# Two layers of HGRN/retention mixing and expert-choice experts, then final norm

A Trainium2 kernel in Tile, and a series of changes to it. Each change is traced through the code, then its result is given.

The kernel runs two layers over 512 tokens of width 1024; each layer is a gated-recurrence and retention mixer followed by sixteen experts that each take 64 tokens. `norm1` multiplies transposed activations by the reciprocal norm and splits them into high and low F32R parts, and `proj` adds three products per weight block into four `pj` PSUM banks. Large SBUF buffers are 21 single-buffer slots handed out by `slot` and returned by `put`, while `pump` and `take` bring weights into them by DMA. Smaller work tiles come from the `t2` and `t4` rings, and PSUM is divided into four `pj` and four `pb` banks. Semaphores are generated from the tile accesses, a tile's slot or bank is reused only after all its accessors, and the body runs under `tc.manual_schedule()`.

## The inputs

The reference program's inputs, by name, type and shape:

~~~text
x: float32 [1, 512, 1024]
norm1_g: float32 [2, 1024]
w_in: float32 [2, 1024, 4608]
ret_norm_g: float32 [2, 512]
hgrn_norm_g: float32 [2, 512]
w_out: float32 [2, 1024, 1024]
lower_bounds: float32 [2, 512]
norm2_g: float32 [2, 1024]
w_router: float32 [2, 1024, 16]
w_gate: float32 [2, 16, 1024, 1024]
w_up: float32 [2, 16, 1024, 1024]
w_down: float32 [2, 16, 1024, 1024]
final_norm_g: float32 [1024]
~~~

## The kernel

This version passes the check below. Parts that the changes do not touch are left out, as marked.

~~~python
from collections import deque
from contextlib import ExitStack
import numpy as np
import concourse.bass as bass
import concourse.tile as tile
from concourse import mybir
F32 = mybir.dt.float32
F32R = mybir.dt.float32r
BF = mybir.dt.bfloat16
U8 = mybir.dt.uint8
AF = mybir.ActivationFunctionType
OP = mybir.AluOpType
P = 128
S = 512
D = 1024
NT = S // P
ND = D // P
NH = 4
DEPTH = 2
NE = 16
CAP = 64
EPS = 1e-6
LEVELS = (1, 2, 4, 8, 16, 32, 64)
N_SLOTS = 21
PIECES = ((0, 512), (512, 256), (768, 256))
def shape_constants():
# ... lines 27 to 38 left out
    lg = np.log1p(-(2.0 ** (-5.0 - np.arange(NH, dtype=np.float64))))[None, :, None]
    scale = P ** -0.5
    c["dec_in"] = (np.exp(lg * np.abs(i[None, None, :] - i[:, None, None])) * scale).astype(np.float32)
    row = np.stack([np.exp(lg[0] * (i[None] + 1)), np.exp(lg[0] * (P - i[None]))], 1)
    c["dec_q"] = np.broadcast_to(row.astype(np.float32), (P, NH, 2, P)).copy()
    col = np.stack([np.exp(lg[0] * (P - 1 - i[None])), np.exp(lg[0] * i[None])], 1) * scale
    c["dec_k"] = np.ascontiguousarray(col.astype(np.float32).transpose(2, 0, 1))
    i = np.arange(P)
    m = np.zeros((P, len(LEVELS), P), np.float32)
    for n, w in enumerate(LEVELS):
        m[:, n] = ((i[:, None] // (2 * w)) == (i[None, :] // (2 * w))) & ((i[:, None] // w) != (i[None, :] // w))
    c["lmask"] = m
# ... lines 51 to 53 left out
    c["slotcol"] = (np.arange(P) % CAP).astype(np.float32)[:, None].copy()
    return c
class Kernel:
    def __init__(self, ctx, tc, a, out, depth=DEPTH, dump=None):
        self.tc, self.nc, self.a, self.out = tc, tc.nc, a, out
        self.depth, self.dump = depth, dump or {}
        pool = lambda name, bufs, **k: ctx.enter_context(tc.tile_pool(name=name, bufs=bufs, **k))
        self.cp = pool("consts", 1)
# ... lines 62 to 70 left out
        self.layer = 0
        self.wq = deque()
        self.loaded = {}
    def slot(self, shape, dt=F32):
        if not self.free:
            raise MemoryError(f"no slot: {[t.name for _, t in self.owner.values()]} {list(self.loaded)}")
        i = self.free.popleft()
        self.n += 1
        t = self.sp.tile([P] + list(shape), dt, tag=f"s{i}", name=f"s{i}_{self.n}")
        self.owner[id(t)] = (i, t)
        return t
    def put(self, *tiles):
        for t in tiles:
            i, _ = self.owner.pop(id(t))
            self.free.append(i)
    def tmp2(self, dt=F32, shape=(512,)):
        self.n += 1
        return self.t2.tile([P] + list(shape), dt, tag="t2", name=f"t2_{self.n}")
    def tmp4(self, shape=(1024,), dt=F32):
        self.n += 1
        return self.t4.tile([P] + list(shape), dt, tag="t4", name=f"t4_{self.n}")
    def small(self, shape, dt=F32, tag=None, bufs=None):
        self.n += 1
        tag = tag or "sm" + "x".join(map(str, shape))
        return self.sm.tile([P] + list(shape), dt, tag=tag, name=f"sm_{self.n}", bufs=bufs)
    def pj(self):
        self.n += 1
        return self.ps.tile([P, 512], F32, tag="pj", name=f"pj_{self.n}", bufs=4)
    def pb(self):
        self.n += 1
        return self.ps.tile([P, 512], F32, tag="pb", name=f"pb_{self.n}", bufs=4)
    def plan(self):
        a = self.a
        for l in range(self.depth):
            for g in self.GROUPS:
                for j in range(2):
                    self.wq.append((("in", l, g, j), a["w_in"][l, j * 512:(j + 1) * 512, g * 512:(g + 1) * 512]
                                    .rearrange("(k p) c -> p k c", p=P), [4, 512]))
            for f in range(2):
                for j in range(2):
                    self.wq.append((("out", l, f, j), a["w_out"][l, j * 512:(j + 1) * 512, f * 512:(f + 1) * 512]
                                    .rearrange("(k p) c -> p k c", p=P), [4, 512]))
            for q in range(NE // 2):
                for j in range(4):
                    for nm in ("w_gate", "w_up"):
                        for e in (2 * q, 2 * q + 1):
                            self.wq.append(((nm, l, e, j), a[nm][l, e, j * 256:(j + 1) * 256, :]
                                            .rearrange("(k p) c -> p k c", p=P), [2, 1024]))
                if q < NE // 2 - 1:
                    for j in range(4):
                        for e in (2 * q, 2 * q + 1):
                            self.wq.append((("w_down", l, e, j), a["w_down"][l, e, j * 256:(j + 1) * 256, :]
                                            .rearrange("(k p) c -> p k c", p=P), [2, 1024]))
                else:
                    for i, (lo, n) in enumerate(PIECES):
                        m = 1024 // n
                        for j in range(ND // m):
                            self.wq.append((("w_down", l, i, j),
                                            [a["w_down"][l, e, j * m * P:(j + 1) * m * P, lo:lo + n]
                                             .rearrange("(k p) c -> p k c", p=P) for e in (2 * q, 2 * q + 1)],
                                            [2, m, n]))
    def pump(self, reserve=0, until=None, ahead=99, kinds=None):
        while self.wq and (kinds is None or self.wq[0][0][0] in kinds or until is not None) and ((len(self.free) > reserve and len(self.loaded) < ahead
                              and self.early() < self.EARLY) or until is not None):
            key, src, shape = self.wq.popleft()
            t = self.slot(shape)
            for i, part in enumerate(src if isinstance(src, list) else [src]):
                self.nc.sync.dma_start(t[:, i] if isinstance(src, list) else t, part)
            self.loaded[key] = t
            if key == until:
                return
    def early(self):
        return sum(1 for k in self.loaded if k[1] > self.layer)
    def take(self, key):
        if key not in self.loaded:
            self.pump(until=key)
        return self.loaded.pop(key)
    def consts(self):
        nc, a, cp = self.nc, self.a, self.cp
        self.rows = self.tmp2(shape=(P,))[:16]
        nc.sync.dma_start(self.rows, a["norm1_g"].rearrange("l (h p) -> (l h) p", p=P))
        self.ident = cp.tile([P, P], F32, name="ident")
        nc.sync.dma_start(self.ident, a["ident"])
        self.eps = cp.tile([P, 1], F32, name="eps")
        nc.vector.memset(self.eps, EPS)
        self.root()
        self.pick = cp.tile([P, 2, 32], F32, name="pick")
# ... lines 158 to 160 left out
    def norm_gain(self):
        nc = self.nc
        pt = self.pb()
        nc.tensor.transpose(pt[:, :16], self.rows, self.ident[:16, :16])
        self.cols1 = self.cp.tile([P, 16], F32, name="cols1")
        nc.vector.tensor_copy(self.cols1, pt[:, :16])
    def more_consts(self):
        nc, a, cp = self.nc, self.a, self.cp
        q = nc.gpsimd
        rows = self.tmp2(shape=(P,))[:40]
        r = 0
        for nm in ("ret_norm_g", "hgrn_norm_g", "lower_bounds", "norm2_g"):
            n = 16 if nm == "norm2_g" else 8
            q.dma_start(rows[r:r + n], a[nm].rearrange("l (h p) -> (l h) p", p=P))
            r += n
        pt = self.pb()
        nc.tensor.transpose(pt[:, :40], rows, self.ident[:40, :40])
        self.cols = cp.tile([P, 40], F32, name="cols")
        nc.vector.tensor_copy(self.cols, pt[:, :40])
        self.lmask = cp.tile([P, len(LEVELS), P], U8, name="lmask")
        lm = self.tmp4([len(LEVELS), P])
        q.dma_start(lm, a["lmask"])
        nc.gpsimd.tensor_copy(self.lmask, lm)
        for nm, shape in (("slots", [CAP]), ("slotcol", [1]), ("fold", [NE]), ("dec_k", [NH, 2])):
            t = cp.tile([P] + shape, F32, name=nm)
            setattr(self, nm, t)
            q.dma_start(t, a[nm])
        u = self.tmp2(shape=(P,))
        q.dma_start(u, a["upto"])
        self.upto, self.all = cp.tile([P, P], BF, name="upto"), cp.tile([P, P], BF, name="all")
        nc.gpsimd.tensor_copy(self.upto, u)
        nc.gpsimd.memset(self.all, 1.0)
        self.lower_bound()
    def lower_bound(self):
        nc, cp = self.nc, self.cp
        lb = cp.tile([P, 8, 4], F32, name="lbwork")
        l0, l1 = self.cols[:, 16:20], self.cols[:, 20:24]
        v = nc.vector
        v.tensor_tensor(lb[:, 0], l0, l1, op=OP.max)
        v.tensor_tensor(lb[:, 1], l0, lb[:, 0], op=OP.subtract)
        v.tensor_tensor(lb[:, 2], l1, lb[:, 0], op=OP.subtract)
        nc.scalar.activation(lb[:, 1:3], lb[:, 1:3], AF.Exp)
        v.tensor_tensor(lb[:, 3], lb[:, 1], lb[:, 2], op=OP.add)
        v.reciprocal(lb[:, 4], lb[:, 3])
        v.tensor_tensor(lb[:, 1], lb[:, 1], lb[:, 4], op=OP.mult)
        v.tensor_tensor(lb[:, 2], lb[:, 2], lb[:, 4], op=OP.mult)
        v.tensor_tensor(lb[:, 5], lb[:, 1], lb[:, 2], op=OP.add)
        v.tensor_tensor(lb[:, 6], lb[:, 5], lb[:, 1], op=OP.subtract)
        v.tensor_scalar(lb[:, 7], lb[:, 6], -1.0, 1.0, op0=OP.mult, op1=OP.add)
        self.lb, self.omlb = lb[:, 6], lb[:, 7]
    def view(self, t, off, dims):
        return bass.AP(tensor=t.tensor, offset=t.offset + off, ap=[list(t.ap[0])] + [list(d) for d in dims])
    def squares(self, tt, part, lo, n, engine):
        nc = self.nc
        hv, s = self.h[tt // 2][:, tt % 2, lo:lo + n], self.ss[:, part, tt:tt + 1]
        junk = self.tmp2(BF)[:, :n]
        if engine is nc.scalar:
            nc.scalar.activation(junk, hv, AF.Square, accum_out=s)
        else:
            nc.vector.scalar_tensor_tensor(junk, hv, 1.0, hv, op0=OP.mult, op1=OP.mult, accum_out=s)
    def new_squares(self):
        self.ss = self.small([3, NT], tag="ss", bufs=2)
    def root(self):
        self.nc.scalar.activation(self.small([1], tag="root", bufs=1), self.eps, AF.Sqrt)
    def rstd(self, a, b, out=None):
        nc, v = self.nc, self.nc.vector
        w = self.small([4, NT], tag="rstd")[:, :, a:b]
        out = w[:, 3] if out is None else out
        v.scalar_tensor_tensor(w[:, 0], self.ss[:, 0, a:b], D * EPS, self.ss[:, 1, a:b], op0=OP.add, op1=OP.add)
        nc.scalar.activation(w[:, 1], w[:, 0], AF.Sqrt, scale=1.0 / D)
        v.reciprocal(w[:, 1], w[:, 1])
        v.tensor_tensor(w[:, 2], w[:, 1], w[:, 1], op=OP.mult)
        v.scalar_tensor_tensor(w[:, 2], w[:, 2], -0.5 / D, w[:, 0], op0=OP.mult, op1=OP.mult)
        v.scalar_tensor_tensor(out, w[:, 2], 1.5, w[:, 1], op0=OP.add, op1=OP.mult)
        return out
    def load_h(self, src):
        self.h = [self.slot([2, D]) for _ in range(2)]
        for tt in range(NT):
            self.nc.sync.dma_start(self.h[tt // 2][:, tt % 2], src[:, tt])
    def begin(self, l):
        self.mix_layer, self.nsplit, self.parts, self.wo = l, 0, {}, {}
        self.mH, self.mL = [None] * 2, [None] * 2
        self.turned = {}
    def turn_in(self, ks, banks):
        for tt in range(NT):
            for k, pt in zip(ks, banks):
                self.nc.tensor.transpose(pt[:, tt * P:(tt + 1) * P], self.h[tt // 2][:, tt % 2, k * P:(k + 1) * P],
                                         self.ident)
        self.turned.update(zip(ks, banks))
    def gain1(self, k):
        return self.cols1[:, 8 * self.mix_layer + k:8 * self.mix_layer + k + 1]
    def evacuate_turned(self, k, x, engine):
        if engine is self.nc.scalar:
            engine.activation(x, self.turned[k], AF.Copy, scale=self.gain1(k))
        else:
            engine.tensor_scalar(x, self.turned[k], self.gain1(k), None, op0=OP.mult)
        self.turned[k] = (x,)
    def norm1(self, l):
        nc, v = self.nc, self.nc.vector
        if l == 0:
            self.begin(0)
            self.new_squares()
            self.norm_gain()
            banks = [self.pj() for _ in range(4)] + [self.pb() for _ in range(4)]
            self.turn_in(range(ND), banks)
            for tt in range(NT):
                self.squares(tt, 0, 0, 512, nc.scalar)
                self.squares(tt, 1, 512, 512, v)
        r = self.rstd(0, NT)
        if l == 0:
            self.evacuate_turned(4, self.tmp2(), nc.scalar)
        else:
            for t in self.h:
                nc.gpsimd.dma_start(self.hd[:, 2 * self.h.index(t):2 * self.h.index(t) + 2], t)
        self.put(*self.h)
        self.split(0)
        pr = self.pb()
        for tt in range(NT):
            nc.tensor.matmul(pr[:, tt * P:(tt + 1) * P], lhsT=r[:, tt:tt + 1].to_broadcast([P, P]), rhs=self.ident,
                             start=True, stop=True)
        rb = self.tmp2()
        nc.scalar.activation(rb, pr, AF.Copy)
        self.xH = [self.slot([4, S], F32R) for _ in range(2)]
        self.xL = [self.slot([4, S], F32R) for _ in range(2)]
        late = None
        for k in range(ND):
            H, L = self.xH[k // 4][:, k % 4], self.xL[k // 4][:, k % 4]
            t = self.turned.pop(k)
            if k % 2 == 0:
                pair = self.tmp4([2, S])
            x = pair[:, k % 2]
            if isinstance(t, tuple):
                v.tensor_tensor(x, t[0], rb, op=OP.mult)
            else:
                v.scalar_tensor_tensor(x, t, self.gain1(k), rb, op0=OP.mult, op1=OP.mult)
            nc.scalar.activation(H, x, AF.Copy)
            if late:
                v.tensor_tensor(*late, op=OP.subtract)
                late = None
            if k % 2:
                nc.gpsimd.tensor_tensor(L, x, H, op=OP.subtract)
            else:
                late = L, x, H
            if k in (1, 3):
                self.split(k // 2)
        if l > 0:
            self.put(self.xg)
    WAIT, RATE = 4, 0.7
    EARLY = 5
    BUDGET = (1.0, 1.0, 1.0, 1.0, 2.2, 1.2)
    GROUPS = (4, 5, 6, 7, 0, 1, 2, 3, 8)
    def split(self, upto):
        nc = self.nc
        while self.nsplit <= min(upto, 4 * len(self.GROUPS) - 1):
            i = self.nsplit
            self.nsplit += 1
            g, j, jj = self.GROUPS[i // 4], i % 4 // 2, i % 2
            if jj == 0:
                self.raw = self.take(("in", self.mix_layer, g, j))
            part = self.slot([2, 2, 512], F32R)
            wh, low = part[:, 0], part[:, 1]
            src = self.raw[:, 2 * jj:2 * jj + 2]
            nc.scalar.activation(wh, src, AF.Copy)
            e = nc.gpsimd if self.GROUPS[i // 4] in (7, 2) and i % 2 or i == 0 else nc.vector
            e.tensor_tensor(low, src, wh, op=OP.subtract)
            self.parts[i] = part
            if jj:
                self.put(self.raw)
    def proj(self, n, natural, evacuate):
        nc = self.nc
        pg = [self.pj() for _ in range(4)]
        for q in range(4):
            self.split(4 * n + q + 1)
            part = self.parts.pop(4 * n + q)
            wh, low = part[:, 0], part[:, 1]
            order = [(c, k2) for k2 in range(2) for c in range(4)] if q < 3 else [(c, k2) for c in range(4) for k2 in range(2)]
            for i, (c, k2) in enumerate(order):
                cs = slice(c * P, (c + 1) * P)
                k = 2 * q + k2
                H, L = wh[:, k2], low[:, k2]
                xh, xl = self.xH[k // 4][:, k % 4], self.xL[k // 4][:, k % 4]
                if natural:
                    ops = ((xh[:, cs], H), (xh[:, cs], L), (xl[:, cs], H))
                else:
                    ops = ((H[:, cs], xh), (L[:, cs], xh), (H[:, cs], xl))
                for m, (lhsT, rhs) in enumerate(ops):
                    nc.tensor.matmul(pg[c], lhsT=lhsT, rhs=rhs, start=(k == 0 and m == 0), stop=(k == ND - 1 and m == 2))
                if k == ND - 1:
                    evacuate(c, pg[c])
                if i == 7:
                    self.put(part)
                if i % 2:
                    yield
    def forget(self, l, d, c, ps):
        nc = self.nc
        F, K = self.F[c // 2][:, c % 2, d], self.K[c // 2][:, c % 2, d]
        nc.scalar.activation(F, ps, AF.Sigmoid)
        nc.scalar.activation(K, ps, AF.Sigmoid, scale=-1.0)
        if l > 0:
            lb, om = self.lb[:, c:c + 1], self.omlb[:, c:c + 1]
            nc.vector.tensor_scalar(F, F, om, lb, op0=OP.mult, op1=OP.add)
            nc.vector.tensor_scalar(K, K, om, None, op0=OP.mult)
    def silu_q(self, c, ps):
        nc = self.nc
        if c == 0:
            self.q = self.slot([NH, S])
        sg = self.tmp2()
        nc.scalar.activation(sg, ps, AF.Sigmoid)
        nc.vector.scalar_tensor_tensor(self.q[:, c], ps, P ** -0.5, sg, op0=OP.mult, op1=OP.mult)
    def copy_out(self, name, c, ps):
        if c == 0:
            setattr(self, name, self.slot([NT, 512]))
        self.nc.scalar.activation(getattr(self, name)[:, c], ps, AF.Copy)
    def gate_out(self, name, row, c, ps):
        nc = self.nc
        if c == 0:
            setattr(self, name, self.slot([NH, S]))
        sg = self.tmp2()
        nc.scalar.activation(sg, ps, AF.Sigmoid)
        nc.vector.scalar_tensor_tensor(getattr(self, name)[:, c], ps, self.cols[:, row + c:row + c + 1], sg,
                                       op0=OP.mult, op1=OP.mult)
    def rotate(self, name, c, ps):
        nc = self.nc
        if c == 0:
            setattr(self, name, self.slot([NH, S]))
        dst = getattr(self, name)[:, c]
        sw = self.tmp2()
        nc.scalar.activation(sw[0:64], ps[64:128], AF.Copy)
        nc.scalar.activation(sw[64:128], ps[0:64], AF.Copy)
        nc.vector.tensor_tensor(dst, ps, self.rope[:, 0], op=OP.mult)
        nc.gpsimd.tensor_tensor(sw, sw, self.rope[:, 1], op=OP.mult)
        nc.vector.tensor_tensor(dst, dst, sw, op=OP.add)
    def level_keys(self, kt, k0, m):
        kv = kt.rearrange("p (j two i) -> p j two i", two=2, i=m)
        for e in range(2):
            src = k0[:, 1 - e].rearrange("p (j two i) -> p j two i", two=2, i=m)[:, :, e]
            self.nc.scalar.activation(kv[:, :, e], src, AF.Copy)
        return kt
    def hgrn_pair(self, hp):
        nc, v = self.nc, self.nc.vector
        heads = (2 * hp, 2 * hp + 1)
        F, K = self.F[hp], self.K[hp]
        Q = self.slot([2, 2, S])
        AT, T, Tn, kd, kt, B = {}, {}, {}, {}, {}, {}
        for c in heads:
            hh = c % 2
            B[c] = self.slot([4, S])
            kd[c], AT[c], Tn[c] = B[c][:, 0], B[c][:, 2].rearrange("p (b t) -> p b t", b=NT), B[c][:, 3]
            v.tensor_tensor(kd[c], K[:, hh, 0], K[:, hh, 1], op=OP.add)
            v.tensor_tensor(Q[:, hh], F[:, hh], self.q[:, None, c].to_broadcast([P, 2, S]), op=OP.mult)
            kt[c] = self.level_keys(B[c][:, 1], K[:, hh], 1)
            T[c] = (F[:, hh], S)
            yield 1.75
        for c in heads:
            sc = self.pb().rearrange("p (b t) -> p b t", b=NT)
            for b in range(NT):
                bs = slice(b * P, (b + 1) * P)
                nc.tensor.matmul(sc[:, b], lhsT=kd[c][:, bs], rhs=self.q[:, c, bs], start=True, stop=True)
            v.tensor_tensor(AT[c], sc, self.ident[:, None, :].to_broadcast([P, NT, P]), op=OP.mult)
            yield 0.65
        for n, m in enumerate(LEVELS):
            J = S // (2 * m)
# ... lines 423 to 448 left out
        W = {}
# ... lines 450 to 487 left out
    def tile_outputs(self, W, val, c, AT, qb, qf):
        nc = self.nc
        po = self.pb()
        for b in range(NT):
            ops = [(val[:, b, c * P:(c + 1) * P], AT[:, b])]
            if b > 0:
                ops.append((W[3][:, b - 1], qf[:, (b - 1) * P:b * P]))
            if b < NT - 1:
                ops.append((W[2][:, b], qb[:, b * P:(b + 1) * P]))
            for i, (lhsT, rhs) in enumerate(ops):
                nc.tensor.matmul(po[:, b * P:(b + 1) * P], lhsT=lhsT, rhs=rhs, start=(i == 0), stop=(i == len(ops) - 1))
        return po
    def hgrn(self):
        for hp in range(2):
            yield from self.hgrn_pair(hp)
        self.put(self.q, self.v2)
    def head_rstd(self):
        nc = self.nc
        pn = self.pb()
        for c in range(NH):
            nc.tensor.matmul(pn[32 * c:32 * c + 32], lhsT=self.pick[:, 0], rhs=self.rsq[c], start=True, stop=c > 0)
        nc.tensor.matmul(pn[:32], lhsT=self.pick[:, 1], rhs=self.hsq, start=False, stop=True)
        self.rr = self.tmp2()
        nc.scalar.activation(self.rr, pn, AF.Sqrt, scale=1.0 / P, bias=self.eps)
        yield 1.0
        nc.vector.reciprocal(self.rr, self.rr)
        yield 3.3
    def row(self, r):
        pt = self.pb()
        g = 32 * (r // 32)
        self.nc.tensor.matmul(pt, lhsT=self.view(self.ident[g:g + 32], r, [[0, P]]), rhs=self.rr[g:g + 32], start=True,
                              stop=True)
        return pt
    def retention(self):
# ... lines 522 to 527 left out
        W, X, AT = {}, {}, {}
        def keys(c):
            sc, pk = self.pb().rearrange("p (b t) -> p b t", b=NT), self.pb().rearrange("p (b t) -> p b t", b=NT)
            X[c] = self.slot([4, 3, P])
            W[c], AT[c] = [X[c][:, i] for i in range(4)], self.tmp2(shape=(NT, P))
            for b in range(NT):
                bs = slice(b * P, (b + 1) * P)
                nc.tensor.transpose(pk[:, b], self.rk[:, c, bs], self.ident)
                nc.tensor.matmul(sc[:, b], lhsT=self.rk[:, c, bs], rhs=self.rq[:, c, bs], start=True, stop=True)
            for d in range(2):
                nc.scalar.activation(W[c][d], pk[:, 1 - d:4 - d], AF.Copy, scale=self.dec_k[:, c, 1 - d:2 - d])
            nc.vector.tensor_tensor(AT[c], sc, dec_in[:, c, None].to_broadcast([P, NT, P]), op=OP.mult)
        def states(c):
            g = float((1.0 - 2.0 ** (-5.0 - c)) ** P)
            self.states(W[c], self.rv, c, lambda d, b: g)
            q = self.rq[:, c].rearrange("p (b t) -> p b t", b=NT)
            for d in range(2):
                nc.gpsimd.tensor_tensor(W[c][d], q[:, d:d + 3], dec_q[:, c, 1 - d, None].to_broadcast([P, 3, P]),
                                        op=OP.mult)
        def out(c):
            zb, zf = (W[c][d].rearrange("p b t -> p (b t)") for d in range(2))
            po = self.tile_outputs(W[c], self.rv, c, AT[c], zb, zf)
            nc.scalar.activation(self.ro[:, c], po, AF.Copy)
            self.rsq[c] = AT[c].rearrange("p b t -> p (b t)")
            nc.scalar.activation(self.rsq[c], po, AF.Square)
            self.put(X[c])
# ... lines 554 to 585 left out
    def mix_out(self, row, c, ps):
# ... lines 587 to 594 left out
        for i in (c - 1, c) if c == NH - 1 else (c - 1,):
            if i >= 0:
                H, L = self.mH[1][:, i], self.mL[1][:, i]
# ... lines 598 to 612 left out
    def lead(self, gen, side=None, budget=0.0):
        credit = 0.0
        for _ in gen:
            self.pump(0, ahead=2, kinds=("in", "out"))
            credit += budget
            while side is not None and credit > 0.0:
                cost = next(side, None)
                if cost is None:
                    break
                credit -= cost
    def mixer(self, l):
# ... lines 624 to 635 left out
        self.hsq = self.t2.tile([P, S], F32, name=f"hsq{l}", tag="tn", bufs=1)
        hg = self.hgrn()
        B = self.BUDGET
# ... lines 639 to 645 left out
        def eighth():
            yield from self.retention()
            for _ in range(4):
                yield next(wo)
# ... lines 650 to 653 left out
        def ninth():
            yield from self.norms()
            yield from wo
# ... lines 657 to 664 left out
    def output(self, l):
# ... lines 666 to 670 left out
        rows = self.t2.tile([P, S], F32, tag="tn", name=f"rows{l}", bufs=1)
# ... lines 672 to 674 left out
        def step(credit):
            while work and next(work[0], True):
                work.popleft()
            while self.later and credit > 0.0:
                cost = next(self.later[0], None)
                if cost is None:
                    self.later.popleft()
                else:
                    credit -= cost
            return min(credit, 0.0)
        credit = 0.0
        for tt, f in ((0, 0), (1, 0), (0, 1), (1, 1), (2, 0), (2, 1), (3, 0), (3, 1)):
            ts, fs = slice(tt * P, (tt + 1) * P), slice(f * 512, (f + 1) * 512)
            po = self.pj()
            for k in range(ND):
                xh, xl = mH[k // 4][:, k % 4, ts], mL[k // 4][:, k % 4, ts]
                H, L = (w[:, k % 4] for w in self.wo[f, k // 4])
# ... lines 692 to 708 left out
    def turn(self, tt, f):
        nc = self.nc
        if f == 0:
            self.hT[tt] = self.tmp4([ND, P])
        pt = self.pb()
        for k in range(4):
            nc.tensor.transpose(pt[:, k * P:(k + 1) * P],
                                self.h[tt // 2][:, tt % 2, (4 * f + k) * P:(4 * f + k + 1) * P], self.ident)
        nc.scalar.activation(self.hT[tt][:, 4 * f:4 * f + 4], pt.rearrange("p (k t) -> p k t", k=4), AF.Copy)
        yield
    def router_weights(self, l):
        nc = self.nc
        self.g2 = self.cols[:, 24 + 8 * l:32 + 8 * l]
        raw = self.tmp2(shape=(ND, NE))
        nc.gpsimd.dma_start(raw, self.a["w_router"][l].rearrange("(k p) e -> p k e", p=P))
        self.wr = self.small([ND, 32], tag="wr", bufs=1)
        nc.gpsimd.memset(self.wr, 0.0)
        nc.gpsimd.tensor_tensor(self.wr[:, :, :NE], raw, self.g2[:, :, None].to_broadcast([P, ND, NE]), op=OP.mult)
    def affinity(self, tt):
# ... lines 728 to 762 left out
        elif tt == 2:
            self.later.append(self.largest(best[:, 1, :CAP], best[:, 0]))
    def largest(self, dst, src):
        v = self.nc.vector
        w = self.tmp2()[:NE, :src.shape[1]]
        for i in range(CAP // 8):
            m8 = dst[:, 8 * i:8 * i + 8]
            v.max(m8, src)
            if i < CAP // 8 - 1:
                v.match_replace(w, m8, src, -1.0)
            src = w
            yield 0.25 + src.shape[1] / 400
    def select(self, l):
        nc, v = self.nc, self.nc.vector
        best = self.best
        a, b = best[:, 1, :CAP], best[:, 0, :CAP]
        last = self.small([1], tag="last", bufs=1)[:NE]
        v.tensor_tensor(a, a, self.view(b, CAP - 1, [[-1, CAP]]), op=OP.max)
        v.tensor_reduce(last, a, axis=mybir.AxisListType.X, op=OP.min)
        pt = self.pb()[:, :NE]
        nc.tensor.transpose(pt, last.to_broadcast([NE, P]), self.ident[:NE, :NE])
        G = self.small([2, NT, NE], BF, tag="G", bufs=1)
        edge = pt[:, None, :].to_broadcast([P, NT, NE])
        v.tensor_tensor(G[:, 0], self.affN, edge, op=OP.is_gt)
        v.tensor_tensor(G[:, 1], self.affN, edge, op=OP.is_equal)
        c = self.small([3, 2, NE], BF, tag="c", bufs=1)
        v.tensor_tensor(c[:, 0], G[:, :, 0], G[:, :, 1], op=OP.add)
        v.tensor_tensor(c[:, 1], c[:, 0], G[:, :, 2], op=OP.add)
        v.tensor_tensor(c[:, 2, 0], c[:, 1, 0], G[:, 0, 3], op=OP.add)
        pc = self.pb()[:, :2 * NT * NE].rearrange("p (a t e) -> p a t e", a=2, t=NT)
        mm = lambda o, w, x, start=False, stop=False: nc.tensor.matmul(o, lhsT=w, rhs=x, start=start, stop=stop)
        mm(pc, self.upto, G, start=True)
        mm(pc[:, :, 1], self.all, G[:, :, 0])
        mm(pc[:, :, 2], self.all, c[:, 0])
        mm(pc[:, :, 3], self.all, c[:, 1])
        mm(pc[:, 1], self.all, c[:, 2, 0, None].to_broadcast([P, NT, NE]), stop=True)
        pos = self.small([2, NT, NE], tag="posN", bufs=1)
        v.tensor_tensor(pos, G, pc, op=OP.mult)
        self.posN = pos[:, 0]
        v.scalar_tensor_tensor(self.posN, pos[:, 0], -1.0, pos[:, 1], op0=OP.add, op1=OP.add)
    def positions(self, l):
        nc = self.nc
        pt = self.pb()
        for tt in range(NT):
            nc.tensor.transpose(pt[:NE, tt * P:(tt + 1) * P], self.posN[:, tt], self.ident)
        nc.scalar.activation(self.pos, pt[:NE], AF.Copy)
# ... lines 809 to 828 left out
    def pair_rows(self, out, q, rows, at):
        for e in range(2):
            col = self.view(self.ident[at:at + NE], at + 2 * q + e, [[0, CAP]])
            self.nc.tensor.matmul(out[e * CAP:(e + 1) * CAP], lhsT=col, rhs=rows, start=True, stop=True)
    def where(self, q):
        nc, v = self.nc, self.nc.vector
        pp = self.pb()
        self.pair_rows(pp, q, self.pos, 32)
        ohT = self.tmp2(F32R)
        v.tensor_scalar(ohT, pp, self.slotcol, None, op0=OP.is_equal)
        pa = self.pb()
        self.pair_rows(pa, q, self.aff, 0)
        gate = self.small([1], tag="gate")
        junk = self.tmp2()
        v.scalar_tensor_tensor(junk, pa, 1.0, ohT, op0=OP.mult, op1=OP.mult, accum_out=gate)
        return ohT, gate
    def expert_pair(self, l, q, gather, before):
# ... lines 846 to 849 left out
        for j in range(4):
            for n, nm in enumerate(("w_gate", "w_up")):
                W = [self.take((nm, l, 2 * q + e, j)) for e in range(2)]
                for k2 in range(2):
                    k = 2 * j + k2
                    for f in range(2):
                        for e in range(2):
                            nc.tensor.matmul(pg[n + 2 * f][e * CAP:(e + 1) * CAP], lhsT=xe[:, k, e * CAP:(e + 1) * CAP],
                                             rhs=W[e][:, k2, f * 512:(f + 1) * 512], start=(k == 0),
                                             stop=(k == ND - 1))
                self.put(*W)
                if q == 1 and j == n == 0:
                    self.acc = [self.slot([2, D]) for _ in range(2)]
                self.pump(0)
            if j == 0:
# ... lines 865 to 870 left out
            if j == 2:
                ohT, gate = self.where(q)
            if q == 0:
                next(self.first, None)
        hid, hT = self.tmp4(), self.tmp4([ND, P])
        for f in range(2):
            hv = hid[:, f * 512:(f + 1) * 512]
            sg = self.tmp2()
            nc.scalar.activation(sg, pg[2 * f], AF.Sigmoid)
            v.tensor_tensor(sg, sg, pg[2 * f], op=OP.mult)
            v.tensor_tensor(hv, sg, pg[2 * f + 1], op=OP.mult)
        for _ in gather:
            pass
        for f in range(2):
            pt = self.pb()
            for k in range(4):
                nc.tensor.transpose(pt[:, k * P:(k + 1) * P], hid[:, (4 * f + k) * P:(4 * f + k + 1) * P], self.ident)
            nc.scalar.activation(hT[:, 4 * f:4 * f + 4], pt.rearrange("p (k c) -> p k c", k=4), AF.Copy)
        yH, yL = [], []
        def weigh(lo, n, py):
            if lo == 0:
                yH.append(self.tmp4(dt=F32R))
                yL.append(self.tmp4(dt=F32R))
            cs = slice(lo, lo + n)
            nc.scalar.activation(yH[0][:, cs], py, AF.Copy, scale=gate)
            v.scalar_tensor_tensor(yL[0][:, cs], py, gate, yH[0][:, cs], op0=OP.mult, op1=OP.subtract)
        def spread(tt, lo, n):
            cs = slice(lo, lo + n)
            pc = self.pb()[:, :n]
            for y in yH[0], yL[0]:
                nc.tensor.matmul(pc, lhsT=ohT[:, tt * P:(tt + 1) * P], rhs=y[:, cs], start=(y is yH[0]), stop=(y is yL[0]))
            dst = (self.h if q >= NE // 2 - 2 else self.acc)[tt // 2][:, tt % 2, cs]
            if q == 0:
                nc.scalar.activation(dst, pc, AF.Copy)
            else:
                v.tensor_tensor(dst, dst, pc, op=OP.add)
        def rest():
            for tt in range(NT):
                for f in range(2):
                    spread(tt, f * 512, 512)
                    yield
        if final:
            last = l == self.depth - 1
            if last:
                self.final_gain()
            else:
                self.begin(l + 1)
                self.xg = self.slot([4, S])
            self.root()
            self.new_squares()
            for i, (lo, n) in enumerate(PIECES):
                py = self.pb()[:, :n]
                m = 1024 // n
                for j in range(ND // m):
                    W = self.take(("w_down", l, i, j))
                    for k2 in range(m):
                        k = m * j + k2
                        for e in range(2):
                            nc.tensor.matmul(py[e * CAP:(e + 1) * CAP], lhsT=hT[:, k, e * CAP:(e + 1) * CAP],
                                             rhs=W[:, e, k2], start=(k == 0), stop=(k == ND - 1))
                    self.put(W)
                    self.pump(0)
                    if i > 0 and j == 1 and not last:
                        self.turn_pieces(i - 1)
                    if i > 0 and j == 0:
                        for tt in range(NT):
                            spread(tt, *PIECES[i - 1])
                            self.squares(tt, i - 1, *PIECES[i - 1], nc.scalar)
                            if last and i == 1:
                                nc.gpsimd.tensor_tensor(self.ys[tt // 2][:, tt % 2, :PIECES[0][1]], self.h[tt // 2][:, tt % 2, :PIECES[0][1]],
                                                        self.gf[:, :PIECES[0][1]], op=OP.mult)
                weigh(lo, n, py)
            v.tensor_tensor(self.ss[:, 0], self.ss[:, 0], self.ss[:, 1], op=OP.add)
            for tt in range(NT):
                spread(tt, lo, n)
                self.squares(tt, 1, lo, n, nc.scalar)
            if not last:
                self.turn_pieces(len(PIECES) - 1)
            return iter(())
        py = [self.pb() for _ in range(2)]
        for j in range(4):
            W = [self.take(("w_down", l, 2 * q + e, j)) for e in range(2)]
            for k2 in range(2):
                k = 2 * j + k2
                for f in range(2):
                    for e in range(2):
                        nc.tensor.matmul(py[f][e * CAP:(e + 1) * CAP], lhsT=hT[:, k, e * CAP:(e + 1) * CAP],
                                         rhs=W[e][:, k2, f * 512:(f + 1) * 512], start=(k == 0), stop=(k == ND - 1))
            self.put(*W)
            self.pump(0)
        if q == NE // 2 - 2:
            for tt in range(NT):
                hv = self.h[tt // 2][:, tt % 2]
                nc.gpsimd.tensor_tensor(hv, hv, self.acc[tt // 2][:, tt % 2], op=OP.add)
            self.put(*self.acc)
            self.pump(0)
        for f in range(2):
            weigh(f * 512, 512, py[f])
        return rest()
    def turn_pieces(self, i):
        lo, n = PIECES[i]
        ks = range(lo // P, (lo + n) // P)
        self.turn_in(ks, [(self.pb if k > 3 else self.pj)() for k in ks])
        if i == 1:
            for k in ks:
                self.evacuate_turned(k, self.xg[:, k % 4], (self.nc.scalar, self.nc.vector)[k % 2])
    def ffn(self, l):
        self.select(l)
        self.xe = {}
        self.first = self.gather(0)
        next(self.first)
        next(self.first)
        rest = iter(())
        n = NE // 2
        for q in range(n):
            rest = self.expert_pair(l, q, self.gather(q + 1) if q + 1 < n else iter(()), rest)
    def final_gain(self):
        self.gf = self.slot([2, D])[:, 0]
        row = self.a["final_norm_g"]
        self.nc.gpsimd.dma_start(self.gf, bass.AP(tensor=row.tensor, offset=row.offset, ap=[[0, P], [1, D]]))
        self.ys = [self.slot([2, D]) for _ in range(2)]
    def final(self):
        nc = self.nc
        out = self.out.rearrange("b (t p) d -> p (b t) d", p=P)
        n = PIECES[0][1]
        for b in range(0, NT, 2):
            r = self.rstd(b, b + 2)
            for tt in (b, b + 1):
                y, h = self.ys[tt // 2][:, tt % 2], self.h[tt // 2][:, tt % 2]
                rt = r[:, tt - b:tt - b + 1]
                nc.scalar.activation(y[:, :n], y[:, :n], AF.Copy, scale=rt)
                nc.vector.scalar_tensor_tensor(y[:, n:], h[:, n:], rt, self.gf[:, n:], op0=OP.mult, op1=OP.mult)
                nc.sync.dma_start(out[:, tt], y)
    def body(self):
        self.plan()
        self.xv = self.a["x"].rearrange("b (t p) d -> p (b t) d", p=P)
        self.hd = self.dp.tile([S, D], F32, name="hd").rearrange("(t p) d -> p t d", p=P)
# ... lines 1008 to 1010 left out
        for l in range(self.depth):
            self.layer = l
            self.mixer(l)
            if "mix" in self.dump and l == self.depth - 1:
                self.final_gain()
                for tt in range(NT):
                    nc = self.nc
                    nc.gpsimd.tensor_tensor(self.ys[tt // 2][:, tt % 2, :512], self.h[tt // 2][:, tt % 2, :512],
                                            self.gf[:, :512], op=OP.mult)
                break
            self.ffn(l)
        self.final()
_INS = ["x", "norm1_g", "w_in", "ret_norm_g", "hgrn_norm_g", "w_out", "lower_bounds", "norm2_g", "w_router",
        "w_gate", "w_up", "w_down", "final_norm_g"]
def body(tc, a, out, **kw):
    with ExitStack() as ctx:
        k = Kernel(ctx, tc, a, out, **kw)
        ctx.enter_context(tc.manual_schedule())
        k.body()
def kernel(**inputs):
# ... lines 1031 to 1033 left out
    host = {n: np.ascontiguousarray(inputs[n]) for n in _INS}
    host.update(shape_constants())
    arrays, aps = {}, {}
    for n, v in host.items():
        arrays[f"in_{n}_dram"] = v
        aps[n] = nc.dram_tensor(f"in_{n}_dram", v.shape, mybir.dt.from_np(v.dtype), kind="ExternalInput").ap()
    out = nc.dram_tensor("out_0_dram", (1, S, D), F32, kind="ExternalOutput").ap()
# ... lines 1041 to 1045 left out
~~~

## The check

Each version is built for the chip and then run in the instruction-level simulator with its race detector on. The run must end, and the outputs must be finite and agree with the reference within bounds. A version can fail by a data race (a PSUM bank conflict among them), a semaphore race, a deadlock, NaN or inf, wrong values, a read of memory that it has not written, or a refusal by the build. The simulator fills memory that was never written with NaN and refuses most reads of bytes that still belong to an earlier tile. Tile gives a tile its slot at its first write; tiles of one tag take their slots in the order in which the code first writes them, while other ready work may be reordered; a deadlock over slots is found when the kernel is built.

## Change 1, to the kernel above

This one passes the check and is taken as given; some later changes start from it.

~~~diff
--- before.py
+++ after.py
@@ -272,7 +272,7 @@
         else:
             for t in self.h:
                 nc.gpsimd.dma_start(self.hd[:, 2 * self.h.index(t):2 * self.h.index(t) + 2], t)
-        self.put(*self.h)
+            self.put(*self.h)
         self.split(0)
         pr = self.pb()
         for tt in range(NT):
@@ -282,25 +282,16 @@
         nc.scalar.activation(rb, pr, AF.Copy)
         self.xH = [self.slot([4, S], F32R) for _ in range(2)]
         self.xL = [self.slot([4, S], F32R) for _ in range(2)]
-        late = None
         for k in range(ND):
             H, L = self.xH[k // 4][:, k % 4], self.xL[k // 4][:, k % 4]
             t = self.turned.pop(k)
-            if k % 2 == 0:
-                pair = self.tmp4([2, S])
-            x = pair[:, k % 2]
+            x = self.tmp2()
             if isinstance(t, tuple):
                 v.tensor_tensor(x, t[0], rb, op=OP.mult)
             else:
                 v.scalar_tensor_tensor(x, t, self.gain1(k), rb, op0=OP.mult, op1=OP.mult)
             nc.scalar.activation(H, x, AF.Copy)
-            if late:
-                v.tensor_tensor(*late, op=OP.subtract)
-                late = None
-            if k % 2:
-                nc.gpsimd.tensor_tensor(L, x, H, op=OP.subtract)
-            else:
-                late = L, x, H
+            (nc.gpsimd if k % 2 else v).tensor_tensor(L, x, H, op=OP.subtract)
             if k in (1, 3):
                 self.split(k // 2)
         if l > 0:
@@ -333,24 +324,24 @@
             self.split(4 * n + q + 1)
             part = self.parts.pop(4 * n + q)
             wh, low = part[:, 0], part[:, 1]
-            order = [(c, k2) for k2 in range(2) for c in range(4)] if q < 3 else [(c, k2) for c in range(4) for k2 in range(2)]
-            for i, (c, k2) in enumerate(order):
+            for c in range(4):
                 cs = slice(c * P, (c + 1) * P)
-                k = 2 * q + k2
-                H, L = wh[:, k2], low[:, k2]
-                xh, xl = self.xH[k // 4][:, k % 4], self.xL[k // 4][:, k % 4]
-                if natural:
-                    ops = ((xh[:, cs], H), (xh[:, cs], L), (xl[:, cs], H))
-                else:
-                    ops = ((H[:, cs], xh), (L[:, cs], xh), (H[:, cs], xl))
-                for m, (lhsT, rhs) in enumerate(ops):
-                    nc.tensor.matmul(pg[c], lhsT=lhsT, rhs=rhs, start=(k == 0 and m == 0), stop=(k == ND - 1 and m == 2))
-                if k == ND - 1:
+                for k2 in range(2):
+                    k = 2 * q + k2
+                    H, L = wh[:, k2], low[:, k2]
+                    xh, xl = self.xH[k // 4][:, k % 4], self.xL[k // 4][:, k % 4]
+                    if natural:
+                        ops = ((xh[:, cs], H), (xh[:, cs], L), (xl[:, cs], H))
+                    else:
+                        ops = ((H[:, cs], xh), (H[:, cs], xl), (L[:, cs], xh))
+                    for i, (lhsT, rhs) in enumerate(ops):
+                        nc.tensor.matmul(pg[c], lhsT=lhsT, rhs=rhs, start=(k == 0 and i == 0),
+                                         stop=(k == ND - 1 and i == 2))
+                if q == 3:
                     evacuate(c, pg[c])
-                if i == 7:
+                if c == 3:
                     self.put(part)
-                if i % 2:
-                    yield
+                yield
     def forget(self, l, d, c, ps):
         nc = self.nc
         F, K = self.F[c // 2][:, c % 2, d], self.K[c // 2][:, c % 2, d]
~~~

## Change 2, to the kernel above

~~~diff
--- before.py
+++ after.py
@@ -273,8 +273,12 @@
             for t in self.h:
                 nc.gpsimd.dma_start(self.hd[:, 2 * self.h.index(t):2 * self.h.index(t) + 2], t)
         self.put(*self.h)
-        self.split(0)
-        pr = self.pb()
+        if l > 0:
+            self.split(0)
+        self.evacuate_turned(0, self.tmp2(), nc.scalar)
+        if l == 0:
+            self.split(0)
+        pr = self.pj()
         for tt in range(NT):
             nc.tensor.matmul(pr[:, tt * P:(tt + 1) * P], lhsT=r[:, tt:tt + 1].to_broadcast([P, P]), rhs=self.ident,
                              start=True, stop=True)
~~~

The edit copies `turned[0]` out of PSUM into a `tmp2` tile in `norm1`, on either side of `split(0)` by layer, and takes `pr` from `pj` instead of `pb`. Two things are to be checked: whether a `pj` bank is released before the first matmul into `pr` in both layers, and whether the `t2` ring can hold the evacuated `turned` tiles together with `rb`.

At layer 0 `banks` gives the four `pj` banks to `turned[0]` to `turned[3]`; for layer 1, `turn_pieces(0)` fills the same tag. `self.evacuate_turned(0, self.tmp2(), nc.scalar)` reads one of these banks and replaces the entry by a tuple, so the bank has no later reader. That read takes data only from its transposes and `cols1`, and it stands before the `pr` matmuls in both layers. `pr` takes the freed bank, `nc.scalar.activation(rb, pr, AF.Copy)` empties it, and the loop's reads of `turned[1]` to `turned[3]` follow. No bank is awaited by its own reader.

At layer 0 three `t2` tiles live into the loop: `turned[4]`, `turned[0]` and `rb`. At layer 1 there are two. The products `x` lie in `tmp4` tiles, and the loop asks for no further `t2` tile. The ring has at least four slots, because the passing kernel keeps `self.rsq[c]` of four heads in `tmp2` tiles for the loop of `head_rstd`. The tuple branch multiplies by `rb` alone, so the gain is applied once.

Verdict: it passes the check.

Result: the version passed the check.

## Change 3, on top of change 1

~~~diff
--- before.py
+++ after.py
@@ -285,7 +285,9 @@
         for k in range(ND):
             H, L = self.xH[k // 4][:, k % 4], self.xL[k // 4][:, k % 4]
             t = self.turned.pop(k)
-            x = self.tmp2()
+            if k % 2 == 0:
+                pair = self.tmp4([2, S])
+            x = pair[:, k % 2]
             if isinstance(t, tuple):
                 v.tensor_tensor(x, t[0], rb, op=OP.mult)
             else:
@@ -961,7 +963,7 @@
     def turn_pieces(self, i):
         lo, n = PIECES[i]
         ks = range(lo // P, (lo + n) // P)
-        self.turn_in(ks, [(self.pb if k > 3 else self.pj)() for k in ks])
+        self.turn_in(ks, [(self.pb if k > 5 else self.pj)() for k in ks])
         if i == 1:
             for k in ks:
                 self.evacuate_turned(k, self.xg[:, k % 4], (self.nc.scalar, self.nc.vector)[k % 2])
~~~

The edit computes `x` in halves of a `tmp4` tile shared by two values of `k`, and makes `turn_pieces` take `pj` banks for `k` 4 and 5. Two things are to be checked: whether each `pair` tile gets a `t4` slot while both its halves are in use, and whether `pj` has banks for those transposes while `turned[0]` to `turned[3]` await their readers.

Both halves of a `pair` are read in their own iterations, by `nc.scalar.activation(H, x, AF.Copy)` and by the subtraction into `L`. The odd iteration's subtraction stands before the first write of the next `pair`. A `pair` thus waits only for earlier work, and `t4` closes no circle.

In layer 0's last expert pair, `turn_pieces(0)` runs at `i` 1, `j` 1 and takes four `pj()` tiles, the whole tag. It evacuates none, so `turned[0]` to `turned[3]` keep all four banks until the `k` loop of the next `norm1`. At `i` 2, `j` 1, `turn_pieces(1)` asks `pj` for `k` 4, since `k > 5` is false, and the first transpose in `turn_in` finds zero banks of four.

`turned[0]` is freed by a `v.scalar_tensor_tensor` that reads `rb`, which is copied from `pr`. The `pr` matmuls come later in the code, whose order `tc.manual_schedule()` keeps; the Trainium skill, "TensorE: Matmul & The Clock Gate", has matmuls start in program order. The transpose waits for that reader, the reader for `pr`, and `pr` stands behind the transpose.

Verdict: it deadlocks.

Result: the version deadlocked.

~~~text
DeadlockException: Deadlock detected!
Tile pj_829_4918 (needed by I-4920, InstMatmult from kernel.py::247) is waiting for a slot of tag 'pj' of pool 'psum' (bufs=4); all of that tag's slots are held by pj_816_4855, pj_817_4856, pj_818_4857, pj_819_4858.
If the tiles on a line above must be live at the same time, raise bufs= for their tag or give some of them another tag.
  line 1034, in kernel: with tile.TileContext(nc) as tc:
~~~

## Change 4, to the kernel above

This one passes the check and is taken as given; a later change starts from it.

~~~diff
--- before.py
+++ after.py
@@ -240,71 +240,54 @@
     def begin(self, l):
         self.mix_layer, self.nsplit, self.parts, self.wo = l, 0, {}, {}
         self.mH, self.mL = [None] * 2, [None] * 2
-        self.turned = {}
+        self.xg = [self.slot([4, S]) for _ in range(2)]
     def turn_in(self, ks, banks):
         for tt in range(NT):
             for k, pt in zip(ks, banks):
                 self.nc.tensor.transpose(pt[:, tt * P:(tt + 1) * P], self.h[tt // 2][:, tt % 2, k * P:(k + 1) * P],
                                          self.ident)
-        self.turned.update(zip(ks, banks))
-    def gain1(self, k):
-        return self.cols1[:, 8 * self.mix_layer + k:8 * self.mix_layer + k + 1]
-    def evacuate_turned(self, k, x, engine):
-        if engine is self.nc.scalar:
-            engine.activation(x, self.turned[k], AF.Copy, scale=self.gain1(k))
-        else:
-            engine.tensor_scalar(x, self.turned[k], self.gain1(k), None, op0=OP.mult)
-        self.turned[k] = (x,)
+    def gain_in(self, ks, banks, engines):
+        nc = self.nc
+        for k, pt, e in zip(ks, banks, engines):
+            x, g = self.xg[k // 4][:, k % 4], self.cols1[:, 8 * self.mix_layer + k:8 * self.mix_layer + k + 1]
+            if e is nc.scalar:
+                e.activation(x, pt, AF.Copy, scale=g)
+            else:
+                e.tensor_scalar(x, pt, g, None, op0=OP.mult)
     def norm1(self, l):
         nc, v = self.nc, self.nc.vector
         if l == 0:
             self.begin(0)
             self.new_squares()
-            self.norm_gain()
-            banks = [self.pj() for _ in range(4)] + [self.pb() for _ in range(4)]
-            self.turn_in(range(ND), banks)
             for tt in range(NT):
                 self.squares(tt, 0, 0, 512, nc.scalar)
                 self.squares(tt, 1, 512, 512, v)
+            self.norm_gain()
+            banks = [self.pb() for _ in range(4)] + [self.pj() for _ in range(4)]
+            self.turn_in(range(ND), banks)
         r = self.rstd(0, NT)
         if l == 0:
-            self.evacuate_turned(4, self.tmp2(), nc.scalar)
+            self.gain_in((0, 1, 2, 4, 3, 5, 6, 7), [banks[k] for k in (0, 1, 2, 4, 3, 5, 6, 7)],
+                         (nc.scalar, v, nc.scalar, v, nc.scalar, v, nc.scalar, v))
         else:
-            for t in self.h:
-                nc.gpsimd.dma_start(self.hd[:, 2 * self.h.index(t):2 * self.h.index(t) + 2], t)
+            for tt in range(NT):
+                nc.sync.dma_start(self.hd[:, tt], self.h[tt // 2][:, tt % 2])
         self.put(*self.h)
-        self.split(0)
         pr = self.pb()
         for tt in range(NT):
             nc.tensor.matmul(pr[:, tt * P:(tt + 1) * P], lhsT=r[:, tt:tt + 1].to_broadcast([P, P]), rhs=self.ident,
                              start=True, stop=True)
-        rb = self.tmp2()
-        nc.scalar.activation(rb, pr, AF.Copy)
         self.xH = [self.slot([4, S], F32R) for _ in range(2)]
         self.xL = [self.slot([4, S], F32R) for _ in range(2)]
-        late = None
         for k in range(ND):
             H, L = self.xH[k // 4][:, k % 4], self.xL[k // 4][:, k % 4]
-            t = self.turned.pop(k)
-            if k % 2 == 0:
-                pair = self.tmp4([2, S])
-            x = pair[:, k % 2]
-            if isinstance(t, tuple):
-                v.tensor_tensor(x, t[0], rb, op=OP.mult)
-            else:
-                v.scalar_tensor_tensor(x, t, self.gain1(k), rb, op0=OP.mult, op1=OP.mult)
+            x = self.xg[k // 4][:, k % 4]
+            v.tensor_tensor(x, x, pr, op=OP.mult)
             nc.scalar.activation(H, x, AF.Copy)
-            if late:
-                v.tensor_tensor(*late, op=OP.subtract)
-                late = None
-            if k % 2:
-                nc.gpsimd.tensor_tensor(L, x, H, op=OP.subtract)
-            else:
-                late = L, x, H
+            (nc.gpsimd if k % 2 else v).tensor_tensor(L, x, H, op=OP.subtract)
             if k in (1, 3):
                 self.split(k // 2)
-        if l > 0:
-            self.put(self.xg)
+        self.put(*self.xg)
     WAIT, RATE = 4, 0.7
     EARLY = 5
     BUDGET = (1.0, 1.0, 1.0, 1.0, 2.2, 1.2)
@@ -321,7 +304,7 @@
             wh, low = part[:, 0], part[:, 1]
             src = self.raw[:, 2 * jj:2 * jj + 2]
             nc.scalar.activation(wh, src, AF.Copy)
-            e = nc.gpsimd if self.GROUPS[i // 4] in (7, 2) and i % 2 or i == 0 else nc.vector
+            e = nc.gpsimd if self.GROUPS[i // 4] in (7, 2) and i % 2 else nc.vector
             e.tensor_tensor(low, src, wh, op=OP.subtract)
             self.parts[i] = part
             if jj:
@@ -915,7 +898,7 @@
                 self.final_gain()
             else:
                 self.begin(l + 1)
-                self.xg = self.slot([4, S])
+                self.split(1)
             self.root()
             self.new_squares()
             for i, (lo, n) in enumerate(PIECES):
@@ -970,10 +953,9 @@
     def turn_pieces(self, i):
         lo, n = PIECES[i]
         ks = range(lo // P, (lo + n) // P)
-        self.turn_in(ks, [(self.pb if k > 3 else self.pj)() for k in ks])
-        if i == 1:
-            for k in ks:
-                self.evacuate_turned(k, self.xg[:, k % 4], (self.nc.scalar, self.nc.vector)[k % 2])
+        banks = [self.pj() for _ in ks]
+        self.turn_in(ks, banks)
+        self.gain_in(ks, banks, [(self.nc.scalar, self.nc.vector)[k % 2] for k in ks])
     def ffn(self, l):
         self.select(l)
         self.xe = {}
~~~

## Change 5, on top of change 4

~~~diff
--- before.py
+++ after.py
@@ -304,7 +304,7 @@
             wh, low = part[:, 0], part[:, 1]
             src = self.raw[:, 2 * jj:2 * jj + 2]
             nc.scalar.activation(wh, src, AF.Copy)
-            e = nc.gpsimd if self.GROUPS[i // 4] in (7, 2) and i % 2 else nc.vector
+            e = nc.gpsimd if self.GROUPS[i // 4] in (7, 2) and i % 2 or i == 0 else nc.vector
             e.tensor_tensor(low, src, wh, op=OP.subtract)
             self.parts[i] = part
             if jj:
@@ -316,24 +316,24 @@
             self.split(4 * n + q + 1)
             part = self.parts.pop(4 * n + q)
             wh, low = part[:, 0], part[:, 1]
-            order = [(c, k2) for k2 in range(2) for c in range(4)] if q < 3 else [(c, k2) for c in range(4) for k2 in range(2)]
-            for i, (c, k2) in enumerate(order):
+            for c in range(4):
                 cs = slice(c * P, (c + 1) * P)
-                k = 2 * q + k2
-                H, L = wh[:, k2], low[:, k2]
-                xh, xl = self.xH[k // 4][:, k % 4], self.xL[k // 4][:, k % 4]
-                if natural:
-                    ops = ((xh[:, cs], H), (xh[:, cs], L), (xl[:, cs], H))
-                else:
-                    ops = ((H[:, cs], xh), (L[:, cs], xh), (H[:, cs], xl))
-                for m, (lhsT, rhs) in enumerate(ops):
-                    nc.tensor.matmul(pg[c], lhsT=lhsT, rhs=rhs, start=(k == 0 and m == 0), stop=(k == ND - 1 and m == 2))
-                if k == ND - 1:
+                for k2 in range(2):
+                    k = 2 * q + k2
+                    H, L = wh[:, k2], low[:, k2]
+                    xh, xl = self.xH[k // 4][:, k % 4], self.xL[k // 4][:, k % 4]
+                    if natural:
+                        ops = ((xh[:, cs], H), (xh[:, cs], L), (xl[:, cs], H))
+                    else:
+                        ops = ((H[:, cs], xh), (H[:, cs], xl), (L[:, cs], xh))
+                    for i, (lhsT, rhs) in enumerate(ops):
+                        nc.tensor.matmul(pg[c], lhsT=lhsT, rhs=rhs, start=(k == 0 and i == 0),
+                                         stop=(k == ND - 1 and i == 2))
+                if q == 3:
                     evacuate(c, pg[c])
-                if i == 7:
+                if c == 3:
                     self.put(part)
-                if i % 2:
-                    yield
+                yield
     def forget(self, l, d, c, ps):
         nc = self.nc
         F, K = self.F[c // 2][:, c % 2, d], self.K[c // 2][:, c % 2, d]
~~~

The edit moves the first split's subtraction to `nc.gpsimd` and makes `proj` finish both `k2` steps of a column block before the next, with the transposed operand order changed. Two things are to be checked: whether each `pg[c]` receives exactly one `start` before all its other products and is complete when `evacuate` reads it, and whether every read of `part` precedes the reuse of its slot.

`pg` is four `pj` tiles of 512 fp32, each a whole 2 KiB bank, so a start in one bank clears nothing in another. For one `c`, `k = 2 * q + k2` still rises from 0 to 7, and `start=(k == 0 and i == 0)` holds once, at its first product. The other 23 of the 24 products add to it. The transposed branch lists the same three pairs with the last two exchanged, which alters only the order of summation. `evacuate(c, pg[c])` at `q == 3` stands after both `k2` steps, so `k` 7 with its stop is already written in the code, and the read depends on it.

`self.put(part)` runs at `c == 3`, after the last matmul that uses `wh` or `low`. A later tile with that slot's tag is first written only after those reads. Each `q` still yields four times, so slots are requested and returned in the same sequence. The first subtraction on `nc.gpsimd` reads `src` and `wh` and writes `low`, all in SBUF slots, and the matmuls wait for `low`.

Verdict: it passes the check.

Result: the version passed the check.

## Change 6, on top of change 2

~~~diff
--- before.py
+++ after.py
@@ -267,9 +267,8 @@
                 self.squares(tt, 0, 0, 512, nc.scalar)
                 self.squares(tt, 1, 512, 512, v)
         r = self.rstd(0, NT)
-        if l == 0:
-            self.evacuate_turned(4, self.tmp2(), nc.scalar)
-        else:
+        if l > 0:
+            self.evacuate_turned(6, self.xg[:, 2], v)
             for t in self.h:
                 nc.gpsimd.dma_start(self.hd[:, 2 * self.h.index(t):2 * self.h.index(t) + 2], t)
         self.put(*self.h)
@@ -283,7 +282,6 @@
             nc.tensor.matmul(pr[:, tt * P:(tt + 1) * P], lhsT=r[:, tt:tt + 1].to_broadcast([P, P]), rhs=self.ident,
                              start=True, stop=True)
         rb = self.tmp2()
-        nc.scalar.activation(rb, pr, AF.Copy)
         self.xH = [self.slot([4, S], F32R) for _ in range(2)]
         self.xL = [self.slot([4, S], F32R) for _ in range(2)]
         late = None
@@ -294,10 +292,16 @@
                 pair = self.tmp4([2, S])
             x = pair[:, k % 2]
             if isinstance(t, tuple):
-                v.tensor_tensor(x, t[0], rb, op=OP.mult)
+                v.tensor_tensor(x, t[0], rb if k else pr, op=OP.mult)
             else:
                 v.scalar_tensor_tensor(x, t, self.gain1(k), rb, op0=OP.mult, op1=OP.mult)
             nc.scalar.activation(H, x, AF.Copy)
+            if k == 0:
+                nc.scalar.activation(rb, pr, AF.Copy)
+                v.tensor_tensor(L, x, H, op=OP.subtract)
+                if l > 0:
+                    self.evacuate_turned(7, self.xg[:, 3], v)
+                continue
             if late:
                 v.tensor_tensor(*late, op=OP.subtract)
                 late = None
@@ -337,7 +341,8 @@
             self.split(4 * n + q + 1)
             part = self.parts.pop(4 * n + q)
             wh, low = part[:, 0], part[:, 1]
-            order = [(c, k2) for k2 in range(2) for c in range(4)] if q < 3 else [(c, k2) for c in range(4) for k2 in range(2)]
+            order = [(c, k2) for k2 in range(2) for c in range(4)] if n == 0 and q < 3 else \
+                [(c, k2) for c in range(4) for k2 in range(2)]
             for i, (c, k2) in enumerate(order):
                 cs = slice(c * P, (c + 1) * P)
                 k = 2 * q + k2
@@ -934,8 +939,6 @@
                                              rhs=W[:, e, k2], start=(k == 0), stop=(k == ND - 1))
                     self.put(W)
                     self.pump(0)
-                    if i > 0 and j == 1 and not last:
-                        self.turn_pieces(i - 1)
                     if i > 0 and j == 0:
                         for tt in range(NT):
                             spread(tt, *PIECES[i - 1])
@@ -945,11 +948,19 @@
                                                         self.gf[:, :PIECES[0][1]], op=OP.mult)
                 weigh(lo, n, py)
             v.tensor_tensor(self.ss[:, 0], self.ss[:, 0], self.ss[:, 1], op=OP.add)
+            if not last:
+                self.turn_pieces(1)
+            pc = [self.pb()[:, :n] for _ in range(NT)]
+            for y in yH[0], yL[0]:
+                for tt in range(NT):
+                    nc.tensor.matmul(pc[tt], lhsT=ohT[:, tt * P:(tt + 1) * P], rhs=y[:, lo:], start=(y is yH[0]), stop=(y is yL[0]))
             for tt in range(NT):
-                spread(tt, lo, n)
-                self.squares(tt, 1, lo, n, nc.scalar)
+                dst = self.h[tt // 2][:, tt % 2, lo:]
+                v.tensor_tensor(dst, dst, pc[tt], op=OP.add)
+                self.squares(tt, 1, lo, n, nc.scalar if tt < NT - 1 else v)
             if not last:
-                self.turn_pieces(len(PIECES) - 1)
+                self.turn_pieces(0)
+                self.turn_pieces(2)
             return iter(())
         py = [self.pb() for _ in range(2)]
         for j in range(4):
@@ -974,10 +985,10 @@
     def turn_pieces(self, i):
         lo, n = PIECES[i]
         ks = range(lo // P, (lo + n) // P)
-        self.turn_in(ks, [(self.pb if k > 3 else self.pj)() for k in ks])
+        self.turn_in(ks, [(self.pj if i else self.pb)() for k in ks])
         if i == 1:
             for k in ks:
-                self.evacuate_turned(k, self.xg[:, k % 4], (self.nc.scalar, self.nc.vector)[k % 2])
+                self.evacuate_turned(k, self.xg[:, k % 4], self.nc.scalar)
     def ffn(self, l):
         self.select(l)
         self.xe = {}
~~~

The edit moves the layer-end transposes after the piece loop, swaps their `pb` and `pj` banks, batches the last piece's spread matmuls, delays the write of `rb`, and narrows the k2-outer order in `proj`. Two things are to be checked: whether `pb` and `pj` free banks in time for `pc`, `turn_pieces` and `pr`, and whether every `turned` entry and `rb` is written before its use in `norm1`.

After the piece loop, `weigh` has read each `py` and the adds have read each spread, so `pb` can empty. `turn_pieces(1)` takes two `pj` banks and evacuates both to `xg`. `pc` takes four `pb` banks with one start each; four adds empty them. `turn_pieces(0)` then takes those four, and `turn_pieces(2)` two of `pj`. At layer 1 `turned[6]` is evacuated before `pr`, so only `turned[7]` stays in `pj`. At layer 0 the evacuation of `turned[0]` frees a `pj` bank for `pr`, and nothing later in `norm1` asks for `pb` while `turned[4]` to `turned[7]` fill it.

The three calls fill keys 4 and 5, 0 to 3, then 6 and 7, before `norm1` pops any. At `k` 0, `rb if k else pr` picks `pr`, its one PSUM operand. `nc.scalar.activation(rb, pr, AF.Copy)` follows in that iteration, and `rb` is read only from `k` 1. The `continue` comes after `L` is written; `late` holds 2, 4 and 6, which iterations 3, 5 and 7 flush.

Verdict: it passes the check.

Result: the version passed the check.

## Change 7, on top of change 6

~~~diff
--- before.py
+++ after.py
@@ -104,8 +104,9 @@
         for l in range(self.depth):
             for g in self.GROUPS:
                 for j in range(2):
-                    self.wq.append((("in", l, g, j), a["w_in"][l, j * 512:(j + 1) * 512, g * 512:(g + 1) * 512]
-                                    .rearrange("(k p) c -> p k c", p=P), [4, 512]))
+                    self.wq.append((("in", l, g, j),
+                                    [a["w_in"][l, i * 256:(i + 1) * 256, g * 512:(g + 1) * 512]
+                                     .rearrange("(k p) c -> p k c", p=P) for i in (2 * j, 2 * j + 1)], [2, 2, 512]))
             for f in range(2):
                 for j in range(2):
                     self.wq.append((("out", l, f, j), a["w_out"][l, j * 512:(j + 1) * 512, f * 512:(f + 1) * 512]
@@ -327,7 +328,7 @@
                 self.raw = self.take(("in", self.mix_layer, g, j))
             part = self.slot([2, 2, 512], F32R)
             wh, low = part[:, 0], part[:, 1]
-            src = self.raw[:, 2 * jj:2 * jj + 2]
+            src = self.raw[:, jj]
             nc.scalar.activation(wh, src, AF.Copy)
             e = nc.gpsimd if self.GROUPS[i // 4] in (7, 2) and i % 2 or i == 0 else nc.vector
             e.tensor_tensor(low, src, wh, op=OP.subtract)
~~~

The edit loads each `w_in` block by two DMAs of 256 rows into a `[2, 2, 512]` slot, and `split` reads `self.raw[:, jj]`. Two things are to be checked: whether `raw[:, jj]` holds the rows that `proj` pairs with `xH` and `xL` at `k = 2 * q + k2`, and whether each read in `split` and each reuse of the slot is ordered against both DMAs.

`plan` cuts block `j` into rows `i * 256:(i + 1) * 256` for `i` equal to `2 * j` and `2 * j + 1`, and `pump` writes them to `t[:, 0]` and `t[:, 1]`. Within each half, `"(k p) c -> p k c"` puts row `128 * k2 + p` at index `k2` of partition `p`. So `raw[:, jj]` holds row `256 * (2 * j + jj) + 128 * k2 + p`. `split` files it at position `2 * j + jj` of its group, and `proj` pops `4 * n + q`; hence `q` equals `2 * j + jj`, and the row is `128 * k + p` with `k = 2 * q + k2`. That is the block that `xH` and `xL` hold at `k`. The slice and `wh` both have 2 by 512 elements per partition.

The two DMAs write disjoint halves of one tile. The activation into `wh` and the subtraction at `jj` depend on the DMA that wrote half `jj`. `self.put(self.raw)` runs only at `jj` 1, after both halves have been read. The slot's next tile is first written after this tile's release, which depends on both DMAs and all four reads.

Verdict: it passes the check.

Result: the version passed the check.

## Change 8, on top of change 6

~~~diff
--- before.py
+++ after.py
@@ -104,8 +104,9 @@
         for l in range(self.depth):
             for g in self.GROUPS:
                 for j in range(2):
-                    self.wq.append((("in", l, g, j), a["w_in"][l, j * 512:(j + 1) * 512, g * 512:(g + 1) * 512]
-                                    .rearrange("(k p) c -> p k c", p=P), [4, 512]))
+                    self.wq.append((("in", l, g, j),
+                                    [a["w_in"][l, i * 256:(i + 1) * 256, g * 512:(g + 1) * 512]
+                                     .rearrange("(k p) c -> p k c", p=P) for i in (2 * j, 2 * j + 1)], [2, 2, 512]))
             for f in range(2):
                 for j in range(2):
                     self.wq.append((("out", l, f, j), a["w_out"][l, j * 512:(j + 1) * 512, f * 512:(f + 1) * 512]
@@ -327,7 +328,7 @@
                 self.raw = self.take(("in", self.mix_layer, g, j))
             part = self.slot([2, 2, 512], F32R)
             wh, low = part[:, 0], part[:, 1]
-            src = self.raw[:, 2 * jj:2 * jj + 2]
+            src = self.raw[:, jj]
             nc.scalar.activation(wh, src, AF.Copy)
             e = nc.gpsimd if self.GROUPS[i // 4] in (7, 2) and i % 2 or i == 0 else nc.vector
             e.tensor_tensor(low, src, wh, op=OP.subtract)
@@ -341,8 +342,7 @@
             self.split(4 * n + q + 1)
             part = self.parts.pop(4 * n + q)
             wh, low = part[:, 0], part[:, 1]
-            order = [(c, k2) for k2 in range(2) for c in range(4)] if n == 0 and q < 3 else \
-                [(c, k2) for c in range(4) for k2 in range(2)]
+            order = [(c, k2) for k2 in range(2) for c in range(4)] if q < 3 else [(c, k2) for c in range(4) for k2 in range(2)]
             for i, (c, k2) in enumerate(order):
                 cs = slice(c * P, (c + 1) * P)
                 k = 2 * q + k2
~~~

The edit loads each `w_in` block by two DMAs into a `[2, 2, 512]` slot read as `self.raw[:, jj]`, and extends the k2-outer matmul order in `proj` to every group for `q < 3`. Two things are to be checked: whether `raw[:, jj]` holds the same weight rows as the old slice, and whether interleaving the four `pg` banks preserves each accumulation and the release of `part`.

The old slice `raw[:, 2 * jj:2 * jj + 2]` of block `j` held 128-row blocks `4 * j + 2 * jj` and the one after it. The new first half is rows from `512 * j`, the second from `512 * j + 256`, each rearranged to two blocks of 128 rows. `raw[:, jj]` starts at row `512 * j + 256 * jj`, which is block `4 * j + 2 * jj`, so both slices hold the same rows in the same order. `src` depends on the DMA of its half, and `raw` is put back after both halves are read.

For `q < 3` the order visits `c` 0 to 3 at `k2` 0, then again at `k2` 1. Each `pg[c]` fills its own 2 KiB bank, and the Trainium skill, "PSUM — Partial Sum Buffer", limits a first matmul's clearing to its bank. `start` holds for each `c` only at `k` 0, `m` 0, before that bank's other 23 products. At `q` 3 the order is `c`-outer, so `k` 7 ends bank `c` before its `evacuate`. `order` always has eight entries, and `i == 7` puts `part` back after its last matmul.

Verdict: it passes the check.

Result: the version passed the check.

## Change 9, on top of change 1

~~~diff
--- before.py
+++ after.py
@@ -961,7 +961,7 @@
     def turn_pieces(self, i):
         lo, n = PIECES[i]
         ks = range(lo // P, (lo + n) // P)
-        self.turn_in(ks, [(self.pb if k > 3 else self.pj)() for k in ks])
+        self.turn_in(ks, [(self.pb if k > 5 else self.pj)() for k in ks])
         if i == 1:
             for k in ks:
                 self.evacuate_turned(k, self.xg[:, k % 4], (self.nc.scalar, self.nc.vector)[k % 2])
~~~

The edit changes the threshold in `turn_pieces`, so that the transposes for `k` 4 and 5 go to `pj` banks and only those for 6 and 7 go to `pb`. Two things are to be checked: whether `pb` still serves `spread` and `pr` in order around `turned[6]` and `turned[7]`, and whether two `pj` banks can be released before the transposes for `k` 4 and 5 must run.

After `turn_pieces(1)`, each `spread` of the last piece takes one `pb` bank, which `v.tensor_tensor(dst, dst, pc, op=OP.add)` empties. `turn_pieces(2)` then takes two for `turned[6]` and `turned[7]`, and `pr` asks for a third of four. Those counts leave `pb` able to serve them.

`turn_pieces(0)`, at `i` 1 and `j` 1 of layer 0's last expert pair, fills all four `pj` banks with `turned[0]` to `turned[3]`. Only `i == 1` evacuates, so their first readers are in the `k` loop of the next `norm1`. At `i` 2, `j` 1 the transpose for `k` 4 needs a fifth `pj` tile and has to wait.

`evacuate_turned(4, ...)` on `nc.scalar` waits for that transpose. Under `tc.manual_schedule()` the last `weigh`, the `Sqrt` in `rstd` and the write of `rb` stand behind it, and the Trainium skill, "PSUM — Partial Sum Buffer", calls ScalarE's queue strict FIFO. The reader of `turned[0]` needs `rb`. The transpose waits for this reader, the reader for `rb`, `rb` for the evacuation, and the evacuation for the transpose: a deadlock with zero free `pj` banks.

Verdict: it deadlocks.

Result: the version deadlocked.

~~~text
DeadlockException: Deadlock detected!
Tile pj_833_4922 (needed by I-4924, InstMatmult from kernel.py::247) is waiting for a slot of tag 'pj' of pool 'psum' (bufs=4); all of that tag's slots are held by pj_820_4859, pj_821_4860, pj_822_4861, pj_823_4862.
If the tiles on a line above must be live at the same time, raise bufs= for their tag or give some of them another tag.
  line 1032, in kernel: with tile.TileContext(nc) as tc:
~~~
